# A change to a kernel

A Trainium2 kernel in raw Bass. Each change is traced through the code before it is run; then its result is given, and at the end why.

## The inputs

From the reference program:

~~~python
D_MODEL = 2048
BATCH = 1
SEQ = 256
DEPTH = 1
NH_MLSTM = 4
DQK_MLSTM = 128
DV_MLSTM = 256
MLSTM_CHUNK = 128
GATE_SOFTCAP = 15.0
NH_MOBA = 8
DH_MOBA = 128
MOBA_BLOCK = 256
MOBA_TOPK = 3
MOBA_Q_CHUNK = 64
D_FF = 4 * D_MODEL
EPS = 1e-6
W_MLSTM = NH_MLSTM * DV_MLSTM
W_MOBA = NH_MOBA * DH_MOBA
IN_SIZES = (NH_MLSTM * DQK_MLSTM, NH_MLSTM * DQK_MLSTM, W_MLSTM, W_MLSTM, 2 * NH_MLSTM,
            W_MOBA, W_MOBA, W_MOBA, 2 * D_MODEL)
IN_COLS = int(sum(IN_SIZES))
IN_SPLITS = tuple(int(s) for s in np.cumsum(IN_SIZES)[:-1])
kernel_name = "hybrid_mlstm_moba_gated_block"
_drawn_inputs = setup_inputs
def setup_inputs(seed: int = 0) -> dict:
    key = jax.random.key(seed)
    ks = jax.random.split(key, 16)
    def nrm(k, shape, scale):
        return jax.random.normal(k, shape, jnp.float32) * scale
    gate_offset = jnp.concatenate([jnp.zeros((NH_MLSTM,), jnp.float32), 3.0 * jnp.ones((NH_MLSTM,), jnp.float32)])
    return {
        "x": nrm(ks[0], (BATCH, SEQ, D_MODEL), 1.0),
        "norm_mix": 1.0 + nrm(ks[1], (DEPTH, D_MODEL), 0.02),
        "w_in": nrm(ks[2], (DEPTH, D_MODEL, IN_COLS), D_MODEL ** -0.5),
        "b_if": gate_offset + nrm(ks[3], (DEPTH, 2 * NH_MLSTM), 0.1),
        "norm_h_mlstm": 1.0 + nrm(ks[4], (DEPTH, W_MLSTM), 0.02),
        "norm_q_moba": 1.0 + nrm(ks[5], (DEPTH, DH_MOBA), 0.02),
        "norm_k_moba": 1.0 + nrm(ks[6], (DEPTH, DH_MOBA), 0.02),
        "w_branch_a": nrm(ks[7], (DEPTH, W_MLSTM, D_MODEL), W_MLSTM ** -0.5),
        "w_branch_b": nrm(ks[8], (DEPTH, W_MOBA, D_MODEL), W_MOBA ** -0.5),
        "w_out": nrm(ks[9], (DEPTH, D_MODEL, D_MODEL), D_MODEL ** -0.5),
        "norm_mlp": 1.0 + nrm(ks[10], (DEPTH, D_MODEL), 0.02),
        "w_up": nrm(ks[11], (DEPTH, D_MODEL, D_FF), D_MODEL ** -0.5),
        "w_down": nrm(ks[12], (DEPTH, D_FF, D_MODEL), D_FF ** -0.5),
    }
def setup_inputs(seed=0):
    import zlib
    import numpy as np
    out = dict(_drawn_inputs(seed))
    spreads = {}
    factors = {'norm_mix': 3.754,
     'norm_h_mlstm': 8.0,
     'norm_q_moba': 8.0,
     'norm_k_moba': 8.0,
     'norm_mlp': 3.283}
    for name, (base, spread) in spreads.items():
        noise = np.random.default_rng([zlib.crc32(name.encode()), seed]).standard_normal(out[name].shape)
        drawn = base * np.exp(spread * noise) if base else spread * noise
        out[name] = __import__('jax').numpy.asarray(drawn.astype(out[name].dtype))
    for name, factor in factors.items():
        out[name] = (out[name] * factor).astype(out[name].dtype)
    return out
~~~

## The kernel

This version passes the check below. Parts that the changes do not touch are left out, as marked.

~~~python
from contextlib import ExitStack
import concourse.bass as bass
from concourse import mybir
P = 128
S, D, FF = 256, 2048, 8192
M = S // P
NA, DK, DV = 4, 128, 256
NB, DH = 8, 128
L = 128
CAP = 15.0
EPS = 1e-6
N = 512
KT = D // P
KL = 4
KH = 2
RAW = 4
RING = 4
IF = 2 * NA
# ... lines 19 to 25 stand in the diff
B_OUT = B_BRANCH + 3 * NN
B_UP = B_OUT + NN
FB = 16
# ... lines 29 to 31 left out
F32R = mybir.dt.float32r
I32 = mybir.dt.int32
ALU = mybir.AluOpType
# ... lines 35 to 41 stand in the diff
def p_mlstm(h):
    return 80 + 4 * h
def p_sv(h):
    return 94 + 3 * h
P_HA = 112
VW = DV + 2
OA = NA * VW
def build(nc, x, norm_mix, w_in, b_if, norm_h, norm_q, norm_k, w_a, w_b, w_out, norm_mlp, w_up, w_down, out):
    w_in_t = w_in[0].rearrange("(t p) n -> p t n", p=P)
# ... lines 51 to 56 left out
    out_t = out[0].rearrange("(m p) n -> p m n", p=P)
    with ExitStack() as ctx:
        def sb(name, shape, dt=F32):
# ... lines 60 to 68 stand in the diff
            pass
        merged = sb("merged", [P, 16, 2, S], F32R)
        qTb = attn[:, 0:2048].rearrange("p (h t) -> p h t", h=NB)
# ... lines 72 to 76 left out
        rows = sb("rows", [P, M, OA + NA * DV])
        va = rows[:, :, 0:OA].rearrange("p m (h c) -> p m h c", c=VW)
        oa = rows[:, :, OA:OA + NA * DV]
        qTa = sb("qTa", [P, NA, S])
        kTa = sb("kTa", [P, NA, S])
        gate = sb("gate", [P, 2, M, N])
        gate_f = gate[:, :, :, :].rearrange("p a m n -> p (a m n)")
        sq = gate_f[:, 0:1024]
# ... lines 85 to 90 left out
        probT_f = probT[:, :, :].rearrange("p b c -> p (b c)")
        ident = sb("ident", [P, P])
        dist = sb("dist", [P, 384])
# ... lines 94 to 100 stand in the diff
        g_col = sb("g_col", [P, 42])
# ... lines 102 to 110 stand in the diff
        x_ss = sb("x_ss", [P, M])
        rstd = sb("rstd", [P, M])
        low = sb("low", [P, 2, M])
# ... lines 114 to 120 stand in the diff
        lw_r = gate_f[0:NA, 1024 + 3 * S:1024 + 3 * S + L]
        m1 = sb("m1", [NA, 1])
        ones_r = sb("ones_r", [NA, L])
# ... lines 124 to 133 left out
        ps = ctx.enter_context(nc.psum_tensor("ps", [P, 8, 512], F32))
        def banks(a, b):
            return ps[:, a:b, :].rearrange("p b c -> p (b c)")
        landed = [sem(f"landed{i}") for i in range(RAW)]
# ... lines 138 to 152 stand in the diff
        st_made, arg_made, e_made, wt_made, sv_made, num_kept, den_kept, hr_in, hr_made, ha_made, ha_turned, ha_hi, \
            ha_lo = (sem(s) for s in ("st_made", "arg_made", "e_made", "wt_made", "sv_made", "num_kept", "den_kept",
                                      "hr_in", "hr_made", "ha_made", "ha_turned", "ha_hi", "ha_lo"))
        mg_made, mg_turned, mg_hi, mg_lo = (sem(s) for s in ("mg_made", "mg_turned", "mg_hi", "mg_lo"))
        xr_landed, x2_summed, x2_turned, x2_hi, x2_lo = (
            sem(s) for s in ("xr_landed", "x2_summed", "x2_turned", "x2_hi", "x2_lo"))
        up_kept, up_read, up_squared, up_hi, up_lo_made = (
            sem(s) for s in ("up_kept", "up_read", "up_squared", "up_hi", "up_lo_made"))
        down_m0 = sem("down_m0")
        down_read, stored = sem("down_read"), sem("stored")
        dve_step, pool_step = sem("dve_step"), sem("pool_step")
# ... lines 164 to 167 left out
        def _(sp):
            def load(blk, k, src):
                if not isinstance(blk, int) or blk >= 1:
# ... lines 171 to 177 stand in the diff
                sp.dma_start(rows[:, :, c], x_t[:, :, c]).then_inc(x_landed[k], 16)
                if k == 0:
                    sp.dma_start(raw[:, 0, 0:KH, :], w_in_t[:, 0:KH, first]).then_inc(first_landed, 16)
                if k == 1:
                    sp.dma_start(raw[:, 0, KH:KL, :], w_in_t[:, KH:KL, first]).then_inc(landed[0], 16)
                if k in (3, 5, 7):
# ... lines 184 to 190 stand in the diff
                    for k in range(4):
                        load(blk + g, k, w_in_t[:, KL * k:KL * k + KL, bass.ds(G_COL + D * g + N * n, N)])
                for k in range(4):
                    w = w_b_t if k < 2 else w_a_t
                    load(blk + 2, k, w[:, KL * (k % 2):KL * (k % 2) + KL, bass.ds(N * n, N)])
            branch_loads(0)
            sp.wait_ge(ha_turned, 1)
            sp.dma_start(rows[:, :, 0:D], x_t).then_inc(xr_landed, 16)
            with sp.Fori(1, NN) as n:
                branch_loads(n)
            with sp.Fori(0, NN) as n:
                for k in range(4):
                    load(B_OUT + n, k, w_out_t[:, KL * k:KL * k + KL, bass.ds(N * n, N)])
# ... lines 204 to 211 left out
            for n in range(NN):
                for m in range(M):
                    sp.wait_ge(down_read, M * (NN + n) + m + 1)
                    sp.dma_start(out_t[:, m, N * n:N * n + N], rows[:, m, N * n:N * n + N]).then_inc(stored, 16)
            sp.wait_ge(stored, 16 * NN * M)
        @block.gpsimd
        def _(pool):
            steps = [0]
            def link(ins):
                steps[0] += 1
                ins.then_inc(pool_step, 1)
                pool.wait_ge(pool_step, steps[0])
            link(pool.memset(ident[:, :], 0.0))
            pool.affine_select(out=ident[:, :], in_=ident[:, :], compare_op=ALU.not_equal, fill=1.0, base=0,
                               pattern=[[-1, P]], channel_multiplier=1).then_inc(c_pool, 1)
# ... lines 227 to 244 stand in the diff
            link(pool.tensor_copy(dist[:, :], dist_i[:, :]))
            for c in (0, 256):
                last = pool.affine_select(out=dist[:, c:c + P], in_=dist[:, c:c + P], compare_op=ALU.is_ge, fill=FAR,
                                          base=0, pattern=[[-1, P]], channel_multiplier=1)
            last.then_inc(c_pool, 1)
            def inverse_rms(out_ap, sum_ap, count, done):
                link(pool.tensor_scalar(sum_ap, sum_ap, 1.0 / count, EPS, ALU.mult, ALU.add))
# ... lines 252 to 254 left out
            inverse_rms(rstd[:, :], x_ss[:, :], D, rstd_made)
            pool.wait_ge(x_turned, 8)
            pool.memset(va[:, :, :, DV:VW], 1.0).then_inc(ones_made, 1)
# ... lines 258 to 266 left out
        def _(act):
            act.dma_start(mix_rows[:, :], norm_mix[0].rearrange("(t p) -> t p", p=P)).then_inc(mix_landed, 16)
            def load_constants():
                act.dma_start(g_rows[0:16, :], norm_mlp[0].rearrange("(t p) -> t p", p=P)).then_inc(c_landed, 16)
                act.dma_start(g_rows[16:24, :], norm_h[0].rearrange("(t p) -> t p", p=P)).then_inc(c_landed, 16)
                act.dma_start(g_rows[24:25, :], norm_q).then_inc(c_landed, 16)
# ... lines 273 to 279 stand in the diff
                else:
# ... lines 281 to 292 stand in the diff
                h = 2 * (g - 8)
                for m in range(M):
                    last = act.activation(va[:, m, h:h + 2, 0:DV],
                                          ps[:, 2 * (g % 2) + m, :].rearrange("p (h c) -> p h c", c=DV), ACT.Copy,
                                          scale=rstd[:, m:m + 1])
                last.then_inc(kept[g % 2], 1)
            def squares(b):
                act.wait_ge(w_used, 8 * b + 8)
# ... lines 301 to 308 stand in the diff
                act.wait_ge(low_made, h + 1)
                if h >= 2:
                    act.wait_ge(p_turned, h - 1)
                act.activation(prob[:, h % 2, 0:128], prob[:, h % 2, 0:128], ACT.Exp, scale=-1.0,
                               bias=low[:, h % 2, 0:1], accum_out=psum_p[:, h % 2, 0:1])
                act.activation(prob[:, h % 2, 128:384], prob[:, h % 2, 128:384], ACT.Exp, scale=-1.0,
                               bias=low[:, h % 2, 1:2], accum_out=psum_p[:, h % 2, 1:2]).then_inc(p_made, 1)
            def exps_mlstm(h):
# ... lines 317 to 319 left out
                act.activation(diag, diag, ACT.Exp, scale=-1.0)
                act.activation(e[:, 128:256], ps[:, 4, 128:256], ACT.Exp, scale=-1.0,
                               bias=cols[:, 2, h:h + 1]).then_inc(e_made, 1)
            def jobs(H):
                if H in (9, 11):
                    m = (H - 9) // 2
                    for q in range(8):
                        act.wait_ge(x_landed[q], 16)
                    if m == 1:
# ... lines 329 to 353 stand in the diff
                        continue
                    if b == 0:
                        act.wait_ge(rstd_made, 1)
# ... lines 357 to 362 left out
                    elif b < 6:
                        keep_rows(b, vb[:, :, N * (b - 4):N * (b - 4) + N])
                    elif b < 10:
                        keep_va(b)
                    else:
                        keep_rows(b, oa[:, :, N * (b - 10):N * (b - 10) + N], ACT.Sigmoid)
                for i in range(4):
                    if H == 8 * i + 17:
                        act.wait_ge(qk_turned, i + 1)
# ... lines 372 to 378 stand in the diff
                        act.wait_ge(qk_turned, 5 + i)
                        dst = qTa if i < 2 else kTa
                        act.activation(dst[:, 2 * (i % 2):2 * (i % 2) + 2, :],
                                       ps[:, 7, :].rearrange("p (h t) -> p h t", h=2), ACT.Copy,
                                       scale=DK ** -0.5 if i < 2 else 1.0).then_inc(qk_kept, 1)
                for h in range(NB):
                    if H == p_moba(h) + 6:
                        exps_moba(h)
                    if H == p_moba(h) + 12:
# ... lines 388 to 390 left out
                        act.activation(probT[:, h % 2, :], ps[:, 5, 0:384], ACT.Copy).then_inc(pt_kept, 1)
                    if H == p_moba(h) + 18:
                        act.wait_ge(hb_made, h + 1)
                        act.activation(branch[:, NB + h, 0, :], ps[:, 6, 0:S], ACT.Copy).then_inc(hb_hi, 1)
# ... lines 395 to 412 left out
            def keep_gate(n, a):
                if not isinstance(n, int):
                    act.wait_ge((mg_turned, mg_made)[a], n)
                act.wait_ge(w_used, 8 * (B_BRANCH + 3 * n + a) + 8)
                for m in range(M):
                    last = act.activation(gate[:, a, m, :], ps[:, 2 * a + m, :], ACT.Sigmoid, scale=rstd[:, m:m + 1])
                last.then_inc(kept[a], 1)
            def merged_hi(n):
                act.wait_ge(mg_turned, n + 1)
                act.activation(merged[:, bass.ds(4 * n, 4), 0, :], banks(4, 6).rearrange("p (t c) -> p t c", t=4),
                               ACT.Copy).then_inc(mg_hi, 1)
            act.wait_ge(c_pool, 1)
            act.activation(warm[:, :], ident[:, 0:1], ACT.Copy)
            act.wait_ge(g_kept, 1)
            for k in range(8):
                if k == 1:
                    load_constants()
                act.wait_ge(x_turned, k + 1)
                for t in range(2 * k, 2 * k + 2):
# ... lines 432 to 439 stand in the diff
                split_hi(H // 8, H % 8)
            for H in range(hn(0) + 8, hn(1) + 8):
                jobs(H)
# ... lines 443 to 458 left out
            for H in range(8 * B_OUT + 8, 8 * B_UP + 12):
                for i in range(NN):
                    if H == 8 * (B_OUT + i) + 13:
                        act.wait_ge(kept[i % 2], 15 + i // 2)
# ... lines 463 to 468 left out
                    if H == 8 * (B_OUT + i) + 14:
                        act.wait_ge(x2_turned, i + 1)
                        b0 = 4 if i < 3 else 0
                        for t in range(4):
                            last = act.activation(xT[:, 4 * i + t, 0, :],
                                                  ps[:, b0 + t // 2, S * (t % 2):S * (t % 2) + S], ACT.Copy,
                                                  scale=g_col[:, G_MLP + 4 * i + t:G_MLP + 4 * i + t + 1])
# ... lines 476 to 478 left out
            for f in range(2):
                blk0 = B_UP + FB * f
                for half in range(2):
                    feat = feats[half]
                    with act.Fori(0, 2) as jj:
                        for u in range(2):
                            j = 4 * half + 2 * jj + u
                            q0 = 4 * ((u + 1) % 2)
                            act.wait_ge(w_used, 8 * (blk0 + j) + 8)
                            act.activation(up_lo, ps[:, q0:q0 + 4, S:2 * S], ACT.Copy).then_inc(up_kept, 1)
                            for i in range(12, 20):
                                if i == 14:
                                    act.wait_ge(up_squared, 8 * f + j + 1)
                                    act.activation(feat[:, bass.ds(4 * (2 * jj + u), 4), 0, :], up_sq,
                                                   ACT.Copy).then_inc(up_hi, 1)
# ... lines 494 to 501 left out
        def _(dve):
            steps = [0]
            def link(ins):
                steps[0] += 1
                ins.then_inc(dve_step, 1)
# ... lines 507 to 514 stand in the diff
                        out=dst[:, t, 1, :], in0=ps[:, b0 + i // 2, S * (i % 2):S * (i % 2) + S],
                        scalar=g_col[:, gain + i:gain + i + 1], in1=dst[:, t, 0, :].bitcast(F32),
                        op0=ALU.mult, op1=ALU.subtract)
                return last
            def turn_blocks(dst, src, first, last, done=None):
                dst = dst.rearrange("p (t m c) -> p m t c", m=M, c=P)
                src = src.rearrange("p m (t c) -> p m t c", c=P)
                for block in range(first, last):
                    r, q = 32 * (block // 4), 32 * (block % 4)
                    turned = dve.transpose(dst[q:q + 32, :, :, r:r + 32], src[r:r + 32, :, :, q:q + 32])
                if done is not None:
                    turned.then_inc(done, 1)
            def if_rows():
                lo, hi = slice(0, L), slice(L, 2 * L)
# ... lines 529 to 532 left out
                link(dve.tensor_tensor(a_r[:, :], gi[:, 0, :], bcum[:, :], ALU.subtract))
            def if_max_rows():
                lo, hi = slice(0, L), slice(L, 2 * L)
                link(dve.tensor_tensor_scan(g_r[:, lo], a_r[:, lo], a_r[:, lo], 0.0, ALU.max, ALU.max))
                link(dve.tensor_scalar(lw_r[:, :], a_r[:, lo], bcum[:, L - 1:L], None, ALU.add))
                link(dve.tensor_tensor(m1[:, :], bcum[:, L - 1:L], g_r[:, L - 1:L], ALU.add))
                link(dve.tensor_tensor_scan(g_r[:, hi], a_r[:, hi], a_r[:, hi], m1[:, 0:1], ALU.max, ALU.max))
                link(dve.tensor_copy(g_parts[0:NA, :], g_r[:, :]))
                dve.tensor_tensor(g_parts[32:32 + NA, :], g_r[:, :], g_parts[0:NA, :].bitcast(F32), ALU.subtract)
                dve.tensor_tensor(m_r[:, :], bcum[:, :], g_r[:, :], ALU.add).then_inc(if_dve, 1)
            def jobs(H):
                if H == 8:
                    dve.wait_ge(g_turned, 2)
# ... lines 546 to 556 stand in the diff
                        dve.wait_ge(kept[i % 2], i // 2 + 1)
                        dve.wait_ge(rms_made, i + 1)
                        dve.tensor_tensor(n3, n3, rms[:, :].unsqueeze(2).to_broadcast([P, 8, DH]),
                                          ALU.mult).then_inc(nat_scaled, 1)
# ... lines 561 to 572 stand in the diff
                    if H == 62 + 5 * i:
                        b = 6 + i // 2
# ... lines 575 to 610 stand in the diff
                    pr = prob[:, h % 2, :]
                    if H == p_moba(h) + 5:
                        dve.wait_ge(sc_made, h + 1)
                        if h == 0:
                            dve.wait_ge(c_pool, 2)
# ... lines 616 to 618 left out
                        link(dve.scalar_tensor_tensor(out=pr, in0=dist[:, :], scalar=2.0 ** (-8.0 * (h + 1) / NB),
                                                      in1=ps[:, 4, 0:384], op0=ALU.mult, op1=ALU.subtract))
# ... lines 621 to 628 left out
                    if H == p_moba(h) + 18:
                        dve.wait_ge(hb_hi, h + 1)
                        dve.tensor_tensor(branch[:, NB + h, 1, :], ps[:, 6, 0:S], branch[:, NB + h, 0, :].bitcast(F32),
                                          ALU.subtract).then_inc(hb_lo, 1)
                for h in range(NA):
                    e = e_t[:, h % 2, :]
                    if H == p_mlstm(h) + 5:
                        dve.wait_ge(st_made, h + 1)
                        dve.scalar_tensor_tensor(out=e[:, 0:128], in0=ps[:, 4, 0:128], scalar=cols[:, 0, h:h + 1],
                                                 in1=late[:, :], op0=ALU.subtract, op1=ALU.max)
                        dve.scalar_tensor_tensor(out=e[:, 256:384], in0=ps[:, 4, 128:256], scalar=cols[:, 1, h:h + 1],
                                                 in1=late[:, :], op0=ALU.subtract, op1=ALU.max).then_inc(arg_made, 1)
# ... lines 641 to 643 left out
                    if H == p_sv(h) + 5:
                        dve.wait_ge(num_kept, h + 1)
# ... lines 646 to 652 stand in the diff
                    link(dve.tensor_tensor(den[:, :, :], den[:, :, :], floor[:, :, :], ALU.max))
                    link(dve.reciprocal(den_r[:, :, :], den[:, :, :]))
                    link(dve.tensor_tensor(num_ss[:, :, :], num_ss[:, :, :], den_r[:, :, :], ALU.mult))
                    dve.tensor_tensor(num_ss[:, :, :], num_ss[:, :, :], den_r[:, :, :], ALU.mult).then_inc(hr_in, 1)
                if H == p_sv(NA - 1) + 8:
                    dve.wait_ge(hr_made, 1)
                    link(dve.tensor_tensor(h_fac[:, :, :], h_rms[:, :, :], den_r[:, :, :], ALU.mult))
# ... lines 660 to 665 left out
                if H == P_HA + 5:
                    dve.wait_ge(ha_hi, 1)
                    turned_lo(branch, range(8), 4, G_H).then_inc(ha_lo, 1)
            def gated_b(n):
                dve.wait_ge(w_used, 8 * (B_BRANCH + 3 * n) + 20)
                dve.wait_ge(kept[1], 7 + 2 * n)
                for m in range(M):
                    last = dve.tensor_tensor(gate[:, 1, m, :], gate[:, 1, m, :], ps[:, m, :], ALU.mult)
                last.then_inc(kept[0], 1)
            def gated_a(n):
                dve.wait_ge(w_used, 8 * (B_BRANCH + 3 * n) + 24)
                for m in range(M):
                    last = dve.tensor_tensor(gate[:, 0, m, :], gate[:, 0, m, :], ps[:, 2 + m, :], ALU.mult)
                last.then_inc(kept[1], 1)
                dve.wait_ge(kept[0], 8 + 2 * n)
                dve.wait_ge(kept[1], 8 + 2 * n)
# ... lines 682 to 691 left out
            def merged_lo(n):
                dve.wait_ge(mg_hi, n + 1)
# ... lines 694 to 700 stand in the diff
            for k in range(8):
                dve.wait_ge(xh_made, k + 1)
                turned_lo(xT, (2 * k, 2 * k + 1), 4 + k % 4, G_MIX + 2 * k).then_inc(xl_made, 1)
                split_lo(0, k)
            for H in range(8, hn(1) + 8):
                jobs(H)
# ... lines 707 to 724 left out
            for H in range(8 * B_OUT + 8, 8 * B_UP + 12):
                for i in range(NN):
                    if H == 8 * (B_OUT + i) + 11:
                        dve.wait_ge(w_used, 8 * (B_OUT + i) + 8)
# ... lines 729 to 732 left out
                        last.then_inc(kept[i % 2], 1)
                    x2 = rows[:, :, N * i:N * i + N]
                    if H == 8 * (B_OUT + i) + 12:
                        dve.wait_ge(kept[i % 2], 15 + i // 2)
# ... lines 737 to 739 left out
                    if H == 8 * (B_OUT + i) + 14:
                        dve.wait_ge(x2_hi, i + 1)
                        turned_lo(xT, range(4 * i, 4 * i + 4), 4 if i < 3 else 0, G_MLP + 4 * i).then_inc(x2_lo, 1)
# ... lines 743 to 748 left out
            def add_down(f, n):
                for m in range(M):
                    if m == 0:
                        dve.wait_ge(down_m0, NN * f + n + 1)
                    else:
                        dve.wait_ge(w_used, 8 * (B_UP + FB * f + 8 + 2 * n) + 16)
# ... lines 755 to 760 left out
            for f in range(2):
                blk0 = B_UP + FB * f
                for half in range(2):
                    feat = feats[half]
                    with dve.Fori(0, 2) as jj:
                        for u in range(2):
# ... lines 767 to 769 left out
                            dve.tensor_tensor(up_sq, ps[:, q0:q0 + 4, 0:S], up_lo, ALU.add).then_inc(up_read, 1)
# ... lines 771 to 773 left out
                            for i in range(12, 20):
                                if i == 14:
                                    dve.wait_ge(up_hi, 8 * f + j + 1)
                                    ft = feat[:, bass.ds(4 * (2 * jj + u), 4), :, :]
                                    dve.tensor_tensor(ft[:, :, 1, :], up_sq, ft[:, :, 0, :].bitcast(F32),
                                                      ALU.subtract).then_inc(up_lo_made, 1)
# ... lines 780 to 788 left out
        def _(pe):
            def half_rows(blk, k, b0, feat, t0, start=False, stop=False, first_done=None):
                pe.wait_ge(lo_made, 8 * blk + k + 1)
                for m in range(M):
                    for i in range(KH):
                        t, s = t0 + i, k % RING
                        hi = feat[:, t, 0, P * m:P * m + P]
                        lo = feat[:, t, 1, P * m:P * m + P]
                        first, end = start and i == 0, stop and i == KH - 1
                        o = ps[:, b0 + m, :] if isinstance(b0, int) else \
                            ps[:, bass.ds(b0 + m, 1), :].rearrange("p a c -> p (a c)")
                        pe.matmul(o, hi, w_hi[:, s, i, :], start=first, stop=False)
                        pe.matmul(o, hi, w_lo[:, s, i, :], start=False, stop=False)
                        last = pe.matmul(o, lo, w_hi[:, s, i, :], start=False, stop=end)
                    if m == 0 and first_done is not None:
                        last.then_inc(first_done, 1)
                last.then_inc(w_used, 1)
            def half_cols(blk, k, q0):
                pe.wait_ge(lo_made, 8 * blk + k + 1)
                s = k % RING
                def by_hi(j, i):
                    t = KH * k + i
                    return pe.matmul(ps[:, q0 + j, :], w_hi[:, s, i, P * j:P * j + P],
                                     xT[:, t, :, :].rearrange("p a c -> p (a c)"), start=t == 0, stop=t == KT - 1)
                def by_lo(j, i):
                    return pe.matmul(ps[:, q0 + j, 0:S], w_lo[:, s, i, P * j:P * j + P], xT[:, KH * k + i, 0, :],
                                     start=False, stop=False)
                for j in range(4):
                    for part in (by_lo, by_hi) if k == 7 else (by_hi, by_lo):
# ... lines 818 to 823 stand in the diff
            def turn_rows(b0, tiles, src, done):
                for i, t in enumerate(tiles):
                    for m in range(M):
                        last = turn(b0 + i // 2, S * (i % 2) + P * m, src[:, m, P * t:P * t + P])
                last.then_inc(done, 1)
            def turn_x(k):
                pe.wait_ge(x_landed[k], 16)
                if k >= 4:
# ... lines 832 to 860 stand in the diff
                    last.then_inc(if_pe, 1)
                for h in range(NB):
# ... lines 863 to 876 left out
                    if p == p_moba(h) + 13:
                        pe.wait_ge(pt_kept, h + 1)
                        if h == 0:
                            pe.wait_ge(kept[0], 3)
                            pe.wait_ge(kept[1], 3)
# ... lines 882 to 887 left out
                        pe.matmul(ps[:, 6, 128:256], v1, pt[:, 256:384], start=False, stop=True).then_inc(hb_made, 1)
                for h in range(NA):
# ... lines 890 to 896 stand in the diff
                        pe.matmul(ps[:, 7, 0:256], kTa[:, h, 0:128], qTa[:, h, :], start=True, stop=True)
                        pe.matmul(ps[:, 7, 256:384], kTa[:, h, 128:256], qTa[:, h, 128:256], start=True, stop=True)
                        pe.matmul(ps[:, 4, 0:S], pick[:, h, :], g_parts, start=True,
                                  stop=True).then_inc(st_made, 1)
                    if p == p_sv(h):
                        pe.wait_ge(wt_made, h + 1)
                        if h == 0:
                            pe.wait_ge(kept[0], 5)
                            pe.wait_ge(kept[1], 5)
                            pe.wait_ge(ones_made, 1)
# ... lines 907 to 917 left out
            pe.wait_ge(c_pool, 1)
# ... lines 919 to 922 left out
            pe.wait_ge(mix_landed, 16)
            turn(3, 0, mix_rows[:, :]).then_inc(g_turned, 1)
# ... lines 925 to 927 left out
            for b in range(N_WIN):
                if b >= 2:
# ... lines 930 to 939 stand in the diff
                        pe.wait_ge(c_landed, 16 * 6)
                        pe.wait_ge(g_kept, 1)
                        turn(3, 16, g_rows[:, :]).then_inc(g_turned, 1)
                    beside(8 * b + k)
            def branch_block(n, after):
                blk = B_BRANCH + 3 * n
                for a in range(2):
                    pe.wait_ge(kept[a], 6 + 2 * n)
                    for k in range(8):
                        half_rows(blk + a, k, 2 * a, xT, 2 * k, start=k == 0, stop=k == 7)
                        after(8 * a + k)
                for k in range(8):
                    a = k // 4
                    if k % 4 == 0:
                        pe.wait_ge(kept[a], 7 + 2 * n)
# ... lines 955 to 961 left out
            for i in range(NN):
                pe.wait_ge(kept[i % 2], 14 + i // 2)
# ... lines 964 to 967 left out
            for f in range(2):
                blk0 = B_UP + FB * f
                for j in range(2):
                    if f == 1:
                        pe.wait_ge(down_read, M * 2 * (j + 1))
                    elif j == 1:
                        pe.wait_ge(kept[0], 16)
                        pe.wait_ge(kept[1], 16)
# ... lines 976 to 1014 left out
~~~

## The check

Each version is built for the chip and then run in the instruction-level simulator with its race detector on. The run must end, and the outputs must be finite and agree with the reference within bounds. A version can fail by a data race, a semaphore race, a deadlock, NaN or inf, wrong values, a read of memory that it has not written, or a refusal by the build. The simulator fills memory that was never written with NaN and refuses most reads of bytes that still belong to an earlier tile.

## Change 1, to the kernel above

~~~diff
--- before.py
+++ after.py
@@ -19,7 +19,9 @@
 IF_COL = 2 * NA * DK + 2 * NA * DV
 B_COL = IF_COL + IF
 G_COL = B_COL + 3 * NB * DH
-W_IN_COLS = [B_COL + N * i for i in range(6)] + [N * i for i in range(6)]
+W_IN_COLS = [B_COL + N, IF_COL] + [B_COL + N * i for i in range(2, 6)] + [N * i for i in range(6)]
+GATES = 1
+NW = N + IF
 N_WIN = len(W_IN_COLS)
 NN = D // N
 B_BRANCH = N_WIN
@@ -35,7 +37,7 @@
 ACT = mybir.ActivationFunctionType
 AX = mybir.AxisListType.X
 QK_BLOCKS = [0, 1, 2, 3, 6, 7]
-P_IF_SUM, P_IF_ADD, P_IF_ROWS, P_IF_COLS = 9, 14, 25, 48
+P_IF_ROWS, P_IF_COLS = 25, 48
 H_IF = 43
 def p_moba(h):
     return 46 + 4 * h
@@ -60,9 +62,10 @@
             return ctx.enter_context(nc.sbuf_tensor(name, shape, dt))
         def sem(name):
             return ctx.enter_context(nc.semaphore(name))
-        raw = sb("raw", [P, RAW, KL, N])
-        w_hi = sb("w_hi", [P, RING, KH, N], F32R)
-        w_lo = sb("w_lo", [P, RING, KH, N], F32R)
+        raw_wide = sb("raw", [P, RAW, KL, NW])
+        hi_wide = sb("w_hi", [P, RING, KH, NW], F32R)
+        lo_wide = sb("w_lo", [P, RING, KH, NW], F32R)
+        raw, w_hi, w_lo = raw_wide[:, :, :, 0:N], hi_wide[:, :, :, 0:N], lo_wide[:, :, :, 0:N]
         xT = sb("xT", [P, KT, 2, S], F32R)
         branch = sb("branch", [P, 16, 2, S], F32R)
         with nc.sbuf_tensor("attn", [P, 8192], F32) as attn:
@@ -94,7 +97,6 @@
         dist_i = prob[:, 0, :].bitcast(I32)
         late = sb("late", [P, P])
         pick = sb("pick", [P, NA, P], F32R)
-        add2 = sb("add2", [16, IF])
         mix_rows = sb("mix_rows", [16, P])
         g_rows = sb("g_rows", [26, P])
         warm = sb("warm", [P, 1])
@@ -102,9 +104,7 @@
         G_MIX, G_MLP, G_H, G_Q, G_K = 0, 16, 32, 40, 41
         bias_i = sb("bias_i", [NA, 1])
         bias_f = sb("bias_f", [NA, 1])
-        wif = sb("wif", [P, KT, IF])
-        wif2 = sb("wif2", [P, KT * 16 + 112], F32R)
-        g_parts = wif2[:, 0:S]
+        g_parts = merged[:, 15, 0, :]
         half_pow = sb("half_pow", [P, 8])
         ssq = sb("ssq", [P, 8])
         rms = sb("rms", [P, 8])
@@ -114,7 +114,6 @@
         psum_p = sb("psum_p", [P, 2, M])
         psum_r = sb("psum_r", [P, 2, M])
         if_nat = sb("if_nat", [P, M, IF])
-        if_raw = rows[0:16, 0, OA:OA + 512].rearrange("p (a t) -> p a t", a=2)
         gi = rows[0:NA, 0, OA + 512:OA + 1024].rearrange("p (a t) -> p a t", a=2)
         t_e, t_l, lf, bcum = (rows[0:NA, 1, OA + S * i:OA + S * i + S] for i in range(4))
         a_r, g_r, m_r = (gate_f[0:NA, 1024 + S * i:1024 + S * i + S] for i in range(3))
@@ -138,15 +137,15 @@
         slot_clear = sem("slot_clear")
         hi_made, lo_made, w_used = sem("hi_made"), sem("lo_made"), sem("w_used")
         kept = [sem("kept0"), sem("kept1")]
-        mix_landed, c_landed, wif_landed, c_pool, g_turned, g_kept, ones_made = (
-            sem(s) for s in ("mix_landed", "c_landed", "wif_landed", "c_pool", "g_turned", "g_kept", "ones_made"))
+        mix_landed, c_landed, c_pool, g_turned, g_kept, ones_made = (
+            sem(s) for s in ("mix_landed", "c_landed", "c_pool", "g_turned", "g_kept", "ones_made"))
         first_landed = sem("first_landed")
         x_landed = [sem(f"x_landed{i}") for i in range(8)]
         x_turned, xh_made, xl_made, x_summed, rstd_made = (
             sem(s) for s in ("x_turned", "xh_made", "xl_made", "x_summed", "rstd_made"))
         ss_made, rms_made, nat_scaled, qk_turned, qk_kept = (
             sem(s) for s in ("ss_made", "rms_made", "nat_scaled", "qk_turned", "qk_kept"))
-        if_hi, if_lo, if_pe, if_act, if_dve = (sem(s) for s in ("if_hi", "if_lo", "if_pe", "if_act", "if_dve"))
+        if_pe, if_act, if_dve = (sem(s) for s in ("if_pe", "if_act", "if_dve"))
         sc_made, low_made, p_made, p_scaled, p_turned, pt_kept, hb_made, hb_hi, hb_lo = (
             sem(s) for s in ("sc_made", "low_made", "p_made", "p_scaled", "p_turned", "pt_kept",
                              "hb_made", "hb_hi", "hb_lo"))
@@ -171,7 +170,8 @@
                     sp.wait_ge(lo_made, 8 * blk - 8 + 2 * k + 2)
                     if not isinstance(blk, int):
                         sp.sem_inc(slot_clear, 1)
-                sp.dma_start(raw[:, k, :, :], src).then_inc(landed[k], 16)
+                dst = raw_wide[:, k, :, :] if isinstance(blk, int) and blk == GATES else raw[:, k, :, :]
+                sp.dma_start(dst, src).then_inc(landed[k], 16)
             first = slice(W_IN_COLS[0], W_IN_COLS[0] + N)
             for k in range(8):
                 c = slice(2 * P * k, 2 * P * k + 2 * P)
@@ -184,7 +184,7 @@
                     load(0, k // 2, w_in_t[:, KL * (k // 2):KL * (k // 2) + KL, first])
             for b in range(1, N_WIN):
                 for k in range(4):
-                    load(b, k, w_in_t[:, KL * k:KL * k + KL, W_IN_COLS[b]:W_IN_COLS[b] + N])
+                    load(b, k, w_in_t[:, KL * k:KL * k + KL, W_IN_COLS[b]:W_IN_COLS[b] + (NW if b == GATES else N)])
             def branch_loads(n):
                 blk = B_BRANCH + 3 * n
                 for g in range(2):
@@ -227,18 +227,13 @@
             pool.memset(half_pow[:, :], -0.5)
             pool.memset(ones_r[:, :], 1.0)
             pool.memset(late[:, :], 0.0)
-            pool.memset(pick[:, :, :].bitcast(F32), 0.0)
-            link(pool.memset(add2[:, :], 0.0))
+            link(pool.memset(pick[:, :, :].bitcast(F32), 0.0))
             pool.affine_select(out=late[:, :], in_=late[:, :], compare_op=ALU.is_ge, fill=MASKED, base=0,
                                pattern=[[1, P]], channel_multiplier=-1)
             link(pool.affine_select(out=pick[:, :, :], in_=pick[:, :, :], compare_op=ALU.not_equal, fill=1.0, base=0,
                                     pattern=[[-1, NA], [0, P]], channel_multiplier=1))
             pool.affine_select(out=pick[:, :, :], in_=pick[:, :, :], compare_op=ALU.not_equal, fill=1.0, base=-32,
                                pattern=[[-1, NA], [0, P]], channel_multiplier=1)
-            link(pool.affine_select(out=add2[:, :], in_=add2[:, :], compare_op=ALU.not_equal, fill=1.0, base=0,
-                                    pattern=[[-1, IF]], channel_multiplier=1))
-            link(pool.affine_select(out=add2[:, :], in_=add2[:, :], compare_op=ALU.not_equal, fill=1.0, base=-IF,
-                                    pattern=[[-1, IF]], channel_multiplier=1))
             pool.iota(dist_i[:, 0:128], pattern=[[-1, P]], base=0, channel_multiplier=1)
             pool.iota(dist_i[:, 128:256], pattern=[[-1, P]], base=P, channel_multiplier=1)
             link(pool.iota(dist_i[:, 256:384], pattern=[[-1, P]], base=0, channel_multiplier=1))
@@ -273,7 +268,6 @@
                 act.dma_start(g_rows[25:26, :], norm_k).then_inc(c_landed, 16)
                 act.dma_start(bias_i[:, :], b_if[0, 0:NA].rearrange("(h a) -> h a", a=1)).then_inc(c_landed, 16)
                 act.dma_start(bias_f[:, :], b_if[0, NA:IF].rearrange("(h a) -> h a", a=1)).then_inc(c_landed, 16)
-                act.dma_start(wif[:, :, :], w_in_t[:, :, IF_COL:IF_COL + IF]).then_inc(wif_landed, 16)
             def split_hi(blk, k):
                 if isinstance(blk, int) and 8 * blk + k == 0:
                     act.wait_ge(first_landed, 16)
@@ -281,12 +275,18 @@
                     act.wait_ge(landed[k // 2], 16 * blk + 16)
                 if not isinstance(blk, int) or 8 * blk + k >= RING:
                     act.wait_ge(w_used, 8 * blk + k - RING + 1)
-                act.activation(w_hi[:, k % RING, :, :], raw[:, k // 2, KH * (k % 2):KH * (k % 2) + KH, :],
+                wide = isinstance(blk, int) and blk == GATES
+                src, dst = (raw_wide, hi_wide) if wide else (raw, w_hi)
+                act.activation(dst[:, k % RING, :, :], src[:, k // 2, KH * (k % 2):KH * (k % 2) + KH, :],
                                ACT.Copy).then_inc(hi_made, 1)
             def keep_rows(g, dst, func=ACT.Copy):
                 act.wait_ge(w_used, 8 * g + 8)
                 for m in range(M):
-                    last = act.activation(dst[:, m, :], ps[:, 2 * (g % 2) + m, :], func, scale=rstd[:, m:m + 1])
+                    if g == GATES:
+                        last = act.activation(dst[:, m, :].rearrange("p (a c) -> p a c", a=2),
+                                              ps[:, 2 + 4 * m:4 + 4 * m, IF:IF + S], func, scale=rstd[:, m:m + 1])
+                    else:
+                        last = act.activation(dst[:, m, :], ps[:, 2 * (g % 2) + m, :], func, scale=rstd[:, m:m + 1])
                 last.then_inc(kept[g % 2], 1)
             def keep_va(g):
                 act.wait_ge(w_used, 8 * g + 8)
@@ -301,8 +301,10 @@
                 if b >= 1:
                     act.wait_ge(rms_made, b)
                 for g in range(M * 4):
-                    c = P * (g % 4)
-                    last = act.activation(sq[:, P * g:P * g + P], ps[:, 2 * (b % 2) + g // 4, c:c + P], ACT.Square,
+                    bank, c = 2 * (b % 2) + g // 4, P * (g % 4)
+                    if b == GATES:
+                        bank, c = 2 + 4 * (g // 4) + g % 4 // 2, IF + P * (g % 2)
+                    last = act.activation(sq[:, P * g:P * g + P], ps[:, bank, c:c + P], ACT.Square,
                                           scale=rstd[:, g // 4:g // 4 + 1], accum_out=ssq[:, g:g + 1])
                 last.then_inc(ss_made, 1)
             def exps_moba(h):
@@ -329,25 +331,16 @@
                         act.wait_ge(x_summed, 1)
                     act.activation(gate_f[:, :], rows[:, m, 0:D], ACT.Square,
                                    accum_out=x_ss[:, m:m + 1]).then_inc(x_summed, 1)
-                if H == 7:
-                    act.wait_ge(wif_landed, 16)
-                    act.wait_ge(if_dve, 1)
-                    act.activation(wif2[:, 0:KT * 16].rearrange("p (t c) -> p t c", c=16)[:, :, 0:IF], wif[:, :, :],
-                                   ACT.Copy).then_inc(if_hi, 1)
-                if H == P_IF_SUM + 5:
-                    act.wait_ge(if_pe, 1)
-                    act.activation(if_raw[:, :, :], ps[0:16, 7, :].rearrange("p (a t) -> p a t", a=2),
-                                   ACT.Copy).then_inc(if_act, 1)
                 if H == H_IF:
-                    act.wait_ge(if_dve, 3)
+                    act.wait_ge(if_dve, 2)
                     act.activation(gi[:, :, :], gi[:, :, :], ACT.Tanh).then_inc(if_act, 1)
                 if H == H_IF + 2:
-                    act.wait_ge(if_dve, 4)
+                    act.wait_ge(if_dve, 3)
                     act.activation(t_e[:, :], t_e[:, :], ACT.Exp, scale=-1.0).then_inc(if_act, 1)
-                    act.wait_ge(if_act, 3)
+                    act.wait_ge(if_act, 2)
                     act.activation(t_l[:, :], t_e[:, :], ACT.Ln, bias=1.0).then_inc(if_act, 1)
                 if H == P_IF_COLS + 6:
-                    act.wait_ge(if_dve, 6)
+                    act.wait_ge(if_dve, 5)
                     act.activation(floor[:, :, :], cols[:, 3:5, :], ACT.Exp, scale=-1.0).then_inc(if_act, 1)
                 for b in range(N_WIN):
                     if H != 8 * b + 12:
@@ -372,7 +365,8 @@
                         act.wait_ge(g_kept, 2)
                         src = banks(4 + 2 * (i % 2), 6 + 2 * (i % 2)).rearrange("p (h t) -> p h t", h=4)
                         dst, g = (qTb, G_Q) if i < 2 else (kTb, G_K)
-                        act.activation(dst[:, 4 * (i % 2):4 * (i % 2) + 4, :], src, ACT.Copy,
+                        h = 4 * ((i + 1) % 2) if i < 2 else 4 * (i % 2)
+                        act.activation(dst[:, h:h + 4, :], src, ACT.Copy,
                                        scale=g_col[:, g:g + 1]).then_inc(qk_kept, 1)
                 for i in range(4):
                     if H == 65 + 5 * i:
@@ -432,8 +426,6 @@
                     last = act.activation(xT[:, t, 0, :], ps[:, 4 + k % 4, S * (t % 2):S * (t % 2) + S], ACT.Copy,
                                           scale=g_col[:, G_MIX + t:G_MIX + t + 1])
                 last.then_inc(xh_made, 1)
-                if k == 7:
-                    jobs(7)
                 split_hi(0, k)
             for H in range(8, hn(0) + 8):
                 jobs(H)
@@ -507,8 +499,10 @@
                 dve.wait_ge(dve_step, steps[0])
             def split_lo(blk, k):
                 dve.wait_ge(hi_made, 8 * blk + k + 1)
-                dve.tensor_tensor(w_lo[:, k % RING, :, :], raw[:, k // 2, KH * (k % 2):KH * (k % 2) + KH, :],
-                                  w_hi[:, k % RING, :, :].bitcast(F32), ALU.subtract).then_inc(lo_made, 1)
+                wide = isinstance(blk, int) and blk == GATES
+                src, hi, lo = (raw_wide, hi_wide, lo_wide) if wide else (raw, w_hi, w_lo)
+                dve.tensor_tensor(lo[:, k % RING, :, :], src[:, k // 2, KH * (k % 2):KH * (k % 2) + KH, :],
+                                  hi[:, k % RING, :, :].bitcast(F32), ALU.subtract).then_inc(lo_made, 1)
             def turned_lo(dst, tiles, b0, gain):
                 for i, t in enumerate(tiles):
                     last = dve.scalar_tensor_tensor(
@@ -546,11 +540,6 @@
                     link(dve.tensor_copy(g_col[:, 16:42], ps[:, 3, 16:42]))
                     dve.tensor_scalar(g_col[:, G_Q:G_Q + 1], g_col[:, G_Q:G_Q + 1], DH ** -0.5, None,
                                       ALU.mult).then_inc(g_kept, 1)
-                if H == 8:
-                    dve.wait_ge(if_hi, 1)
-                    w = wif2[:, 0:KT * 16].rearrange("p (t c) -> p t c", c=16)
-                    dve.tensor_tensor(w[:, :, IF:16], wif[:, :, :], w[:, :, 0:IF].bitcast(F32),
-                                      ALU.subtract).then_inc(if_lo, 1)
                 for i in range(4):
                     n3 = nat[i % 2].rearrange("p m (h c) -> p (m h) c", c=DH)
                     if H == 8 * i + 14:
@@ -561,12 +550,12 @@
                     if H == 8 * i + 15:
                         dve.wait_ge(nat_scaled, i + 1)
                         if i == 1:
-                            dve.wait_ge(if_dve, 2)
+                            dve.wait_ge(if_dve, 1)
                         if i == 2:
                             dve.wait_ge(qk_kept, 1)
                         if i == 3:
                             dve.wait_ge(qk_kept, 2)
-                            dve.wait_ge(if_dve, 3)
+                            dve.wait_ge(if_dve, 2)
                         turn_blocks(banks(4 + 2 * (i % 2), 6 + 2 * (i % 2)), nat[i % 2], 0, 8)
                     if H == 8 * i + 16:
                         turn_blocks(banks(4 + 2 * (i % 2), 6 + 2 * (i % 2)), nat[i % 2], 8, 16, qk_turned)
@@ -575,36 +564,37 @@
                         dve.wait_ge(kept[b % 2], b // 2 + 1)
                         dve.wait_ge(qk_kept, 4 + i)
                         if i == 0:
-                            dve.wait_ge(if_dve, 6)
+                            dve.wait_ge(if_dve, 5)
                         turn_blocks(ps[:, 7, :], nat[b % 2][:, :, S * (i % 2):S * (i % 2) + S], 0, 8)
                     if H == 63 + 5 * i:
                         b = 6 + i // 2
                         turn_blocks(ps[:, 7, :], nat[b % 2][:, :, S * (i % 2):S * (i % 2) + S], 8, 16, qk_turned)
-                if H == P_IF_ADD + 5:
-                    dve.wait_ge(if_pe, 2)
+                if H == 8 * GATES + 12:
+                    dve.wait_ge(w_used, 8 * GATES + 8)
+                    dve.wait_ge(rstd_made, 1)
                     dve.memset(g_parts.bitcast(F32), 0.0)
                     for m in range(M):
-                        last = dve.tensor_scalar(if_nat[:, m, :], ps[:, 7, IF * m:IF * m + IF], rstd[:, m:m + 1], None,
+                        last = dve.tensor_scalar(if_nat[:, m, :], ps[:, 2 + 4 * m, 0:IF], rstd[:, m:m + 1], None,
                                                  ALU.mult)
                     last.then_inc(if_dve, 1)
                 if H == P_IF_ROWS + 8:
-                    dve.wait_ge(if_pe, 3)
+                    dve.wait_ge(if_pe, 1)
                     for a, bias in enumerate((bias_i, bias_f)):
                         last = dve.tensor_scalar(gi[:, a, :], ps[0:NA, 7, S * a:S * a + S], bias[:, 0:1], 1.0 / CAP,
                                                  ALU.add, ALU.mult)
                     last.then_inc(if_dve, 1)
                 if H == H_IF + 1:
-                    dve.wait_ge(if_act, 2)
+                    dve.wait_ge(if_act, 1)
                     link(dve.tensor_scalar(gi[:, :, :], gi[:, :, :], CAP, None, ALU.mult))
                     dve.scalar_tensor_tensor(out=t_e[:, :], in0=gi[:, 1, :], scalar=-1.0, in1=gi[:, 1, :],
                                              op0=ALU.mult, op1=ALU.max).then_inc(if_dve, 1)
                 if H == H_IF + 3:
-                    dve.wait_ge(if_act, 4)
+                    dve.wait_ge(if_act, 3)
                     if_rows()
                 if H == H_IF + 4:
                     if_max_rows()
                 if H == P_IF_COLS + 5:
-                    dve.wait_ge(if_pe, 4)
+                    dve.wait_ge(if_pe, 2)
                     dve.tensor_copy(cols[:, :, :], ps[:, 7, 0:5 * NA].rearrange("p (a h) -> p a h", h=NA))\
                        .then_inc(if_dve, 1)
                 for h in range(NB):
@@ -646,7 +636,7 @@
                         dve.tensor_copy(den[:, :, h], ps[:, 5:7, DV:DV + 1].rearrange("p m c -> p (m c)"))\
                            .then_inc(den_kept, 1)
                 if H == p_sv(NA - 1) + 6:
-                    dve.wait_ge(if_act, 5)
+                    dve.wait_ge(if_act, 4)
                     dve.wait_ge(den_kept, NA)
                     link(dve.scalar_tensor_tensor(out=den[:, :, :], in0=den[:, :, :], scalar=-1.0, in1=den[:, :, :],
                                                   op0=ALU.mult, op1=ALU.max))
@@ -694,7 +684,6 @@
                 mg = merged[:, bass.ds(4 * n, 4), :, :]
                 dve.tensor_tensor(mg[:, :, 1, :], banks(4, 6).rearrange("p (t c) -> p t c", t=4),
                                   mg[:, :, 0, :].bitcast(F32), ALU.subtract).then_inc(mg_lo, 1)
-            dve.memset(wif2[:, :].bitcast(F32), 0.0).then_inc(if_dve, 1)
             dve.wait_ge(g_turned, 1)
             dve.tensor_copy(g_col[:, 0:16], ps[:, 3, 0:16]).then_inc(g_kept, 1)
             dve.wait_ge(g_kept, 1)
@@ -818,6 +807,21 @@
                         for i in range(KH):
                             last = part(j, i)
                 last.then_inc(w_used, 1)
+            def gate_rows(k):
+                pe.wait_ge(lo_made, 8 * GATES + k + 1)
+                cols_of = (slice(0, IF + S), slice(IF + S, NW))
+                for m in range(M):
+                    for i in range(KH):
+                        t, s = 2 * k + i, k % RING
+                        hi, lo = (xT[:, t, a, P * m:P * m + P] for a in range(2))
+                        out_of = (ps[:, 2 + 4 * m, 0:IF + S], ps[:, 3 + 4 * m, IF:IF + S])
+                        for o, c in zip(out_of, cols_of):
+                            pe.matmul(o, hi, hi_wide[:, s, i, c], start=t == 0, stop=False)
+                        for o, c in zip(out_of, cols_of):
+                            pe.matmul(o, hi, lo_wide[:, s, i, c], start=False, stop=False)
+                        for o, c in zip(out_of, cols_of):
+                            last = pe.matmul(o, lo, hi_wide[:, s, i, c], start=False, stop=t == KT - 1)
+                last.then_inc(w_used, 1)
             def turn(dst_bank, col, src):
                 r, c = src.shape
                 return pe.transpose(ps[0:c, dst_bank, col:col + r], src, ident[0:r, 0:r])
@@ -832,29 +836,15 @@
                     pe.wait_ge(xl_made, k - 3)
                 turn_rows(4 + k % 4, (2 * k, 2 * k + 1), rows, x_turned)
             def beside(p):
-                if p == P_IF_SUM:
-                    pe.wait_ge(if_lo, 1)
-                    for t in range(KT):
-                        last = pe.matmul(ps[:, 7, :], wif2[:, 16 * t:16 * t + P],
-                                         xT[:, t, :, :].rearrange("p a c -> p (a c)"), start=t == 0, stop=t == KT - 1)
-                    last.then_inc(if_pe, 1)
-                if p == P_IF_ADD:
-                    pe.wait_ge(if_act, 1)
-                    pe.wait_ge(c_pool, 2)
-                    for m in range(M):
-                        for a in range(2):
-                            last = pe.matmul(ps[:, 7, IF * m:IF * m + IF], if_raw[:, a, P * m:P * m + P], add2[:, :],
-                                             start=a == 0, stop=a == 1)
-                    last.then_inc(if_pe, 1)
                 if p == P_IF_ROWS:
-                    pe.wait_ge(if_dve, 2)
+                    pe.wait_ge(if_dve, 1)
                     pe.wait_ge(qk_kept, 2)
                     for a in range(2):
                         for m in range(M):
                             last = turn(7, S * a + P * m, if_nat[:, m, NA * a:NA * a + NA])
                     last.then_inc(if_pe, 1)
                 if p == P_IF_COLS:
-                    pe.wait_ge(if_dve, 5)
+                    pe.wait_ge(if_dve, 4)
                     pe.wait_ge(qk_kept, 4)
                     for i, r in enumerate((a_r[:, 0:L], a_r[:, L:S], lw_r[:, :], m_r[:, 0:L], m_r[:, L:S])):
                         last = turn(7, NA * i, r)
@@ -890,7 +880,8 @@
                     if p == p_mlstm(h):
                         if h == 0:
                             pe.wait_ge(qk_kept, 8)
-                            pe.wait_ge(if_dve, 6)
+                            pe.wait_ge(c_pool, 2)
+                            pe.wait_ge(if_dve, 5)
                             pe.wait_ge(low_made, NB)
                         else:
                             pe.wait_ge(wt_made, h)
@@ -930,10 +921,15 @@
                     pe.wait_ge(kept[b % 2], b // 2)
                 elif b == 1:
                     pe.wait_ge(g_kept, 2)
+                if b == GATES + 2:
+                    pe.wait_ge(if_dve, 1)
                 for k in range(8):
                     if b == 0:
                         pe.wait_ge(xl_made, k + 1)
-                    half_rows(b, k, 2 * (b % 2), xT, 2 * k, start=k == 0, stop=k == 7)
+                    if b == GATES:
+                        gate_rows(k)
+                    else:
+                        half_rows(b, k, 2 * (b % 2), xT, 2 * k, start=k == 0, stop=k == 7)
                     if b == 0 and k < 6:
                         turn_x(k + 2)
                     if b == 0 and k == 4:
~~~

### Trace

1. Hunks, in order.
- `W_IN_COLS`: block 0 becomes `B_COL + N`, and block 1 starts at `IF_COL`. `GATES = 1`, `NW = 520`.
- `P_IF_SUM` and `P_IF_ADD` go.
- `raw`, `w_hi`, `w_lo` become 512-wide views of 520-wide tensors.
- `add2`, `wif`, `wif2`, `if_raw` go. `g_parts` becomes `merged[:, 15, 0, :]`.
- Semaphores `wif_landed`, `if_hi`, `if_lo` go.
- Load, `split_hi` and `split_lo` are wide for block 1.
- Pool drops the `add2` work.
- `keep_rows` and `squares` use banks 2, 3, 6, 7 for block 1.
- Counts of `if_dve`, `if_act`, `if_pe` are renumbered.
- The head order of `qTb` is swapped.
- `if_nat` is made at H = 20 from banks 2 and 6.
- PE gains `gate_rows` and two waits.

2. Columns. `B_COL = IF_COL + 8`, so block 1 loads 8 gate columns followed by the q columns of heads 0 to 3. Block 0 holds heads 4 to 7. `h = 4 * ((i + 1) % 2)` gives 4 for i = 0 and 0 for i = 1. The mapping agrees, and k keeps its own order.

3. Widths and space. The DMA for b = 1 has destination [P, 4, 520] and source 520 columns. In `raw` and both rings the growth is 512 + 256 + 256 = 1024 bytes per partition. Removing `wif` frees 512 and `wif2` frees 1472, so SBUF shrinks. Slot reuse waits still count `lo_made` and `w_used` once per k.

4. `gate_rows` by hand. For m = 0, columns 0:264 go to bank 2 columns 0:264, and columns 264:520 go to bank 3 columns 8:264. For m = 1 the banks are 6 and 7. At k = 0, i = 0 each bank sees exactly one `start`, so no second group clears its bits. At t = 15 the last product carries `stop`. Each output stays within 2 KiB. `last.then_inc(w_used, 1)` gives one increment per k, so block 1 ends at `w_used` 16.

5. Are banks 6 and 7 free before block 1? `turn_x` uses `4 + k % 4`, so k = 6 and 7 use those banks. ACT reads them, then DVE reads them and raises `xl_made` to 8. PE waits `xl_made, k + 1` at k = 7 of block 0. That closes the earlier use. Bank 3's turn of `g_rows` is closed by `g_kept, 2`.

6. Who writes banks 6 and 7 next? DVE `turn_blocks` for i = 1 at H = 23, after `nat_scaled` 2, which needs `kept[1]` 1 and `rms_made` 2. Thus ACT's squares and copies of block 1 are over. It also waits `if_dve, 1`. PE's bank 7 use at p = 25 waits `qk_kept, 2`. Bank 2's next PE writer is block 3, which waits `kept[1]` 1 and the new `if_dve, 1`. Each following writer is held.

7. Counts. `if_dve`: `if_nat` 1, `gi` 2, `t_e` 3, `m_r` 4, `cols` 5. `if_act`: Tanh 1, Exp 2, Ln 3, floor 4. `if_pe`: rows 1, columns 2. Every printed wait matches. The removed `c_pool, 2` wait returns on PE before `pick` is used.

8. Could H = 20 stall DVE? It needs `w_used` 16 and `rstd_made` 1. Block 1's last PE step needs `lo_made` 16, issued by DVE at H = 15. `rstd_made` follows ACT's work at H = 9 and 11 through Pool. PE's `if_dve, 1` at block 3 needs only that DVE step. No cycle appears.

9. Do ACT and DVE meet in a bank at H = 20? DVE runs:
- `dve.wait_ge(w_used, 8 * GATES + 8)`
- `dve.wait_ge(rstd_made, 1)`
- then reads `ps[:, 2 + 4 * m, 0:IF]`, that is banks 2 and 6, all 128 partitions.

ACT at `8 * b + 12` with b = 1 is also H = 20. `squares(1)` waits the same `w_used` 16 and `rms_made` 1, then reads banks 2, 3, 6 and 7 from column 8. `keep_rows(1)` reads the same banks behind `w_used` 16. Both engines are released by one PE increment.

10. Does something else order them? The ACT reads wait on `w_used`, `rstd_made` and `rms_made`. None of these is raised by the new DVE reads. DVE's next wait on `kept[1]` for block 1 stands at H = 22, after the `if_nat` reads. `if_dve` 1 is awaited by DVE and PE only, as printed. Lines 357 to 362, where block 1's call sits, are left out but unchanged. A wait already there would have been written for the old numbering, in which `if_dve` 1 was a start-of-kernel memset. So no edge joins ACT's reads of banks 2 and 6 to DVE's.

11. Disjoint columns do not help. The Trainium skill's PSUM page states that two engines on one bank and quadrant at once raise `PSUM_COLLISION`, with ScalarE read against VectorE read included, even at disjoint columns of the bank. The older code keeps such readers apart: DVE's read of column `DV` of banks 5 and 6 comes after `dve.wait_ge(num_kept, h + 1)`. The old `if_nat` came from bank 7 alone, with no ACT reader beside it. The new one shares its banks with the q columns.

12. `g_parts`. `merged` has 8192 floats per partition and is allocated after `attn` is released, evidently at the same place. `merged[:, 15, 0, :]` is floats 7680 to 7935 of that span. `qTb` takes 0:2048. Lines 72 to 76, which place further views, are left out. If `nat` reaches there, DVE's `memset(g_parts)` at H = 20 would also meet ACT's `keep_rows(1)` with no order between them. This cannot be settled from the printed lines. The later writers of `merged` come in the branch phase, after the mLSTM reads.

13. Operand legality: `g_parts.bitcast(F32)` for memset matches the former use, and PE reads an F32R view with [P, 256]. The 264-column moving operand is below 512. `keep_rows` writes [P, 2, 256] from two banks, with equal shapes on both sides.

14. Weighing. Arithmetic, counts and reuse all close. What stays open is the pair of H = 20 readers on banks 2 and 6. They are released together and ordered by nothing, a PSUM bank conflict. The possible `g_parts` overlap would be the same kind of fault. The forecast is a data race; the main doubt is whether two reads count for the detector.

Verdict before the run: it fails with a data race (chance of passing: 27 in 100).

### Result

The version failed with a data race.

~~~text
PsumBankConflict: PSUM bank conflict (core 0): DVE READ(ps) and the earlier Activation READ(ps) both use PSUM bank 2, partitions 0-31, and nothing orders them: the earlier instruction is Activation instruction #59 and engine DVE is only synchronized with Activation instructions through #57.
Prior Instruction I-813 : ACT Activation out=[dt.float32@gate_set+128:[[2048, 128], [1, 128]], dt.float32@ssq_set+1:[[8, 128], [1, 1]]] in=[dt.float32@ps_set+1160:[[4096, 128], [1, 128]], 0, dt.float32@rstd_set:[[2, 128], [1, 1]], 0] func=ActivationFunctionType.Square 
Current Instruction I-2570 : DVE TensorScalarPtr out=[dt.float32@if_nat_set:[[16, 128], [1, 8]]] in=[dt.float32@ps_set+1024:[[4096, 128], [1, 8]], dt.float32@rstd_set:[[2, 128], [1, 1]]] op0=AluOpType.mult reverse0=False op1=AluOpType.bypass reverse1=False apply_transpose=False is_tensor_scalar_addr=False is_scalar_tensor_tensor=False is_tensor_tensor_scan=False negate_second_output=False 
~~~

## Trying a fix

Step 9 found this fault. ACT #59 is `squares(1)` at g = 1: offset 1160 is bank 2, column 136. DVE's offset 1024 is the `if_nat` read at bank 2, column 0. DVE must first wait for both ACT readers, through `rms_made` 2 and `kept[1]` 1.

~~~diff
--- before.py
+++ after.py
@@ -572,4 +572,6 @@
                 if H == 8 * GATES + 12:
                     dve.wait_ge(w_used, 8 * GATES + 8)
+                    dve.wait_ge(kept[GATES % 2], 1)
+                    dve.wait_ge(rms_made, GATES + 1)
                     dve.wait_ge(rstd_made, 1)
                     dve.memset(g_parts.bitcast(F32), 0.0)
~~~

`kept[1]` 1 ends the copies of block 1 and `rms_made` 2 ends its squares, so banks 2 and 6 pass to DVE in order. DVE already needs both counts at H = 22, and ACT's H = 20 work needs `lo_made` 16 from H = 15, so no cycle appears. The next bank 2 writer still waits for `if_dve` 1. The main remaining risk is `g_parts` inside `merged`, which may overlap a live view set by left-out lines and then give wrong values. Chance of passing: 77 in 100.

The patched version failed with a data race.

~~~text
RaceCondition: Single-core race (core 0)
READ(attn) without proper synchronization with prior op WRITE(merged) which is DVE instruction #57, but this READ is only synchronized with DVE instructions through #54.
Prior Instruction I-2571 : DVE Memset wait:S[rstd_made]>=1 out=[dt.float32@merged_set+7680:[[8192, 128], [1, 256]]] mode=Const constant=0 
Current Instruction I-2580 : DVE TensorTensor wait:S[rms_made]>=2 out=[dt.float32@attn_set+7168:[[8192, 128], [1, 1024]]] in=[dt.float32@attn_set+7168:[[8192, 128], [1, 1024]], dt.float32@rms_set:[[8, 128], [1, 8], [0, 128]]] op=AluOpType.mult  update:S[nat_scaled]++1
~~~

### A second try, on top of the first

The run shows that the PSUM fault is gone and that a second fault, which it hid, now shows. DVE #57 clears `merged` floats 7680 to 7935, which is `g_parts`. The read at H = 22 covers `attn` 7168 to 8191, and its `rms` operand and `nat_scaled` update make it the scaling of `nat[1]`. `merged` takes the released bytes of `attn`, so `g_parts = merged[:, 15, 0, :]` wipes q data. Another wait would only order that damage. `g_parts` must live from H = 20 to the mLSTM products, while `nat[1]` is refilled by block 7, so it cannot share those bytes; here it gets bytes of its own. That costs 1024 bytes per partition; the removed tensors freed 2016 and the wide ones took 1024, leaving 32 too few. Moving the 64-byte `if_nat` into the columns of `rows` that `if_raw` vacated closes that gap.

~~~diff
--- before.py
+++ after.py
@@ -105,5 +105,5 @@
         bias_i = sb("bias_i", [NA, 1])
         bias_f = sb("bias_f", [NA, 1])
-        g_parts = merged[:, 15, 0, :]
+        g_parts = sb("g_parts", [P, S], F32R)[:, :]
         half_pow = sb("half_pow", [P, 8])
         ssq = sb("ssq", [P, 8])
@@ -114,5 +114,5 @@
         psum_p = sb("psum_p", [P, 2, M])
         psum_r = sb("psum_r", [P, 2, M])
-        if_nat = sb("if_nat", [P, M, IF])
+        if_nat = rows[:, 0, OA:OA + M * IF].rearrange("p (m c) -> p m c", m=M)
         gi = rows[0:NA, 0, OA + 512:OA + 1024].rearrange("p (a t) -> p a t", a=2)
         t_e, t_l, lf, bcum = (rows[0:NA, 1, OA + S * i:OA + S * i + S] for i in range(4))
~~~

`g_parts` no longer shares bytes with `attn`, and SBUF ends 32 bytes per partition below the original total. `if_nat` is written after `rstd_made`, hence after the squares of x, and after `w_used` 16, hence after the turns. Its next overwriter is block 10 at H = 92, behind `w_used` 88, long after PE's read at p = 25. The remaining risk is a left-out view on those `rows` columns, or a further hidden fault in the new block 1 path. Chance of passing: 82 in 100.

The patched version passed the check.

The run confirms the waits and the move of `g_parts` together; no hunk passed alone, and nothing ran on a chip. The patch cures both faults. It gives up the change's placement in `merged` and DVE's reads beside ACT's. `rms_made` 2 may be more order than needed: `squares` is called in left-out lines. "the columns of `rows` that `if_raw` vacated" holds for partitions 0 to 15 (`rows[0:16, 0, OA:OA + 512]`); `if_nat` takes all 128. "leaving 32 too few" counts against the original total. The printed lines do not show how much room that total left, so the move of `if_nat` may not have been needed.

## Why change 1 failed

The Trainium skill's PSUM page gives the first rule: two engines may not be in one bank and quadrant at once, two reads included. Before the change `if_nat` came from bank 7, with no ACT reader beside it.

The second rule is about lifetime: bytes taken over from a released tensor stay in use until its views are dead. `wif2` had bytes of its own.

A chip would be harmed by overlapping reads, which return wrong data.

The trace in hindsight. The forecast was right. Steps 9 to 11 decided it: two readers released by one `w_used` count, with no edge between them. Step 6's wait on `kept[1]` stands at 8 * 1 + 14 = 22, after H = 20.

Step 10 rested on left-out lines around the call of `squares`; the first message settles that nothing there ordered the pair, and also step 14's doubt whether two reads count.

Step 12 left open whether `g_parts` meets `nat`. The first try's run settled it: the same bytes hold `nat[1]`. Step 12 looked for a missing order with `keep_rows(1)`, but once `kept[1]` supplied that order the fault remained, because the `memset` destroys q data still to be scaled. Step 14 was wrong to say that reuse all closes and that the overlap would be the same kind of fault: the bytes were still in use, and a wait cannot mend that. The second try therefore moved the data, and the patched version passed.

Step 3's sizes recount: 512 + 256 + 256 = 1024 bytes added; 512 + 1472 freed, and `add2` frees 32 more.

To carry over. When a change puts a small side result into PSUM banks that another engine already reads, check that the two readers are ordered with each other, since a shared wait on the producer's count orders neither and disjoint columns of one bank and quadrant still conflict. When it also moves a buffer into bytes shared with a released tensor, check that every view there is dead for the buffer's whole life.
